# A change to a kernel

A Trainium2 kernel in raw Bass for eight cores. Each change is traced through the code before it is run; then its result is given, and at the end why.

## The inputs

From the reference program:

~~~python
D_MODEL = 1024
BATCH = 16
SEQ = 2048
DEPTH = 1
D_MIX = D_MODEL
D_CONV = D_MIX // 2
CONV_WIDTH = 31
D_POOL = D_MIX - D_CONV
POOL_WINDOWS = (2, 4, 8, 16)
POOL_GROUPS = len(POOL_WINDOWS)
POOL_GROUP_DIM = D_POOL // POOL_GROUPS
D_IN = 2 * D_CONV + D_POOL
N_MEM = 256
XATTN_HEADS = 4
XATTN_HEAD_DIM = D_MODEL // XATTN_HEADS
D_FF = 2816
FFN_CONV_WIDTH = 3
EPS = 1e-6
def setup_inputs(seed: int = 0) -> dict:
    key = jax.random.key(seed)
    ks = jax.random.split(key, 24)
    f32 = jnp.float32
    def nrm(k, shape, scale):
        return jax.random.normal(k, shape, f32) * scale
    def gain(k, shape):
        return 1.0 + 0.05 * jax.random.normal(k, shape, f32)
    L = DEPTH
    return {
        "x": jax.random.normal(ks[0], (BATCH, SEQ, D_MODEL), f32),
        "mem": jax.random.normal(ks[1], (BATCH, N_MEM, D_MODEL), f32),
        "norm_mix_g": gain(ks[2], (L, D_MODEL)),
        "w_in": nrm(ks[3], (L, D_MODEL, D_IN), D_MODEL ** -0.5),
        "conv_dw_w": nrm(ks[4], (L, CONV_WIDTH, D_CONV), CONV_WIDTH ** -0.5),
        "conv_dw_b": nrm(ks[5], (L, D_CONV), 0.02),
        "conv_ln_g": gain(ks[6], (L, D_CONV)),
        "conv_ln_b": nrm(ks[7], (L, D_CONV), 0.02),
        "pool_w": nrm(ks[8], (L, POOL_GROUPS, POOL_GROUP_DIM, POOL_GROUP_DIM), POOL_GROUP_DIM ** -0.5),
        "pool_scale": gain(ks[9], (L, D_POOL)),
        "w_out": nrm(ks[10], (L, D_MIX, D_MODEL), D_MIX ** -0.5),
        "norm_xattn_g": gain(ks[11], (L, D_MODEL)),
        "norm_mem_g": gain(ks[12], (L, D_MODEL)),
        "w_q": nrm(ks[13], (L, D_MODEL, D_MODEL), D_MODEL ** -0.5),
        "w_kv": nrm(ks[14], (L, D_MODEL, 2 * D_MODEL), D_MODEL ** -0.5),
        "w_o": nrm(ks[15], (L, D_MODEL, D_MODEL), D_MODEL ** -0.5),
        "norm_ffn_g": gain(ks[16], (L, D_MODEL)),
        "w_up": nrm(ks[17], (L, D_MODEL, 2 * D_FF), D_MODEL ** -0.5),
        "ffn_dw_w": nrm(ks[18], (L, FFN_CONV_WIDTH, 2 * D_FF), FFN_CONV_WIDTH ** -0.5),
        "ffn_dw_b": nrm(ks[19], (L, 2 * D_FF), 0.02),
        "w_down": nrm(ks[20], (L, D_FF, D_MODEL), D_FF ** -0.5),
        "norm_final_g": gain(ks[21], (D_MODEL,)),
    }
~~~

## The kernel

This version passes the check below. Parts that the changes do not touch are left out, as marked.

~~~python
import numpy as np
from contextlib import ExitStack
import concourse.bass as bass
import concourse.mybir as mybir
from concourse.bass_utils import run_bass_kernel_spmd
F32 = mybir.dt.float32
BF16 = mybir.dt.bfloat16
I32 = mybir.dt.int32
AF = mybir.ActivationFunctionType
ALU = mybir.AluOpType
AX = mybir.AxisListType
NCORES = 8
NSEQ = 2
D = 1024
KD = 8
SEQ = 2048
BT = 512
NB = NSEQ * SEQ // BT
BPS = SEQ // BT
NTILE = NB * 4
NMEM = 256
DFF = 2816
NFF = DFF // 128
CW = 31
NJ = 9
EPS = 1e-6
WRING = 6
DOWN_AT = (1, 4, 7, 10, 13, 16, 19, 21)
T3_AT = (8, 11, 14, 17)
V_GMIX, V_GX, V_GMEM, V_GFFN = 0, 8, 16, 24
V_CB, V_LNG, V_LNB, V_PSC = 32, 48, 64, 80
V_FW = 84
V_FB = V_FW + 44 * 3
V_CW = V_FB + 44
V_N = V_CW + 16 * NJ * 4
class Sig:
    def __init__(self, sem, table, first):
        self.sem = sem
        self.n = 0
        self.table = table
        self.first = first
    def ev(self, key, by=1):
        self.n += by
        self.table[key] = self.n
        return self.sem, by
    def at(self, key):
        return self.sem, (self.table.get(key, 1) if self.first else self.table[key])
def build_program():
    tables = {}
    emit_program(tables, True)
    return emit_program(tables, False)
def emit_program(tables, first):
    nc = bass.Bass("TRN2", target_bir_lowering=False)
    dx = nc.dram_tensor("x", [NSEQ, SEQ, D], F32, kind="ExternalInput").ap()
    dmem = nc.dram_tensor("mem", [NSEQ, NMEM, D], F32, kind="ExternalInput").ap()
    dvec = nc.dram_tensor("vecs", [128, V_N], F32, kind="ExternalInput").ap()
    dgfin = nc.dram_tensor("gfinb", [128, D], F32, kind="ExternalInput").ap()
    dw_in = nc.dram_tensor("w_in", [128, 12, KD, 128], F32, kind="ExternalInput").ap()
    dpoolw = nc.dram_tensor("pool_w", [128, 4, 128], F32, kind="ExternalInput").ap()
    dw_out = nc.dram_tensor("w_out", [128, KD, D], F32, kind="ExternalInput").ap()
    dw_qt = nc.dram_tensor("w_qt", [128, KD, D], F32, kind="ExternalInput").ap()
    dw_k = nc.dram_tensor("w_k", [128, KD, D], F32, kind="ExternalInput").ap()
    dw_v = nc.dram_tensor("w_v", [128, KD, D], F32, kind="ExternalInput").ap()
    dw_o = nc.dram_tensor("w_o", [128, KD, D], F32, kind="ExternalInput").ap()
    dw_up = nc.dram_tensor("w_up", [NFF * 128, 2 * D], F32, kind="ExternalInput").ap()
    dw_down = nc.dram_tensor("w_down", [128, NFF, D], F32, kind="ExternalInput").ap()
    dx1 = nc.dram_tensor("x1", [NSEQ, SEQ, D], F32, kind="Internal").ap()
    dx2 = nc.dram_tensor("x2", [NSEQ, SEQ, D], F32, kind="Internal").ap()
    dwub = nc.dram_tensor("wub", [NFF * 128, 2 * D], BF16, kind="Internal").ap()
    dout = nc.dram_tensor("out", [NSEQ, SEQ, D], F32, kind="ExternalOutput").ap()
    with ExitStack() as st:
# ... lines 72 to 74 left out
        def alloc(shape, dt, at):
            sz = 2 if dt == BF16 else 4
            for s_ in shape[1:]:
                sz *= s_
            off = at[0]
            at[0] += (sz + 31) // 32 * 32
            assert at[0] <= top, ("SBUF overflow", at[0] - top)
            nalloc[0] += 1
            return nc.alloc_sbuf_tensor_at("t%d" % nalloc[0], list(shape), dt, offset=off)
# ... lines 84 to 86 left out
        vecs = alloc([128, V_N], F32, cur)
        gx16 = alloc([128, KD], F32, cur)
        invc = alloc([128, 4, 4, 4], F32, cur)
        fH = alloc([128, 2, 44, 2], F32, cur)
# ... lines 91 to 106 left out
        w_in = alloc([128, 12, KD, 128], BF16, o)
        hT = alloc([128, 2, KD, BT], BF16, o)
        th = alloc([128, 2, BT], F32, o)
        glT = alloc([128, 4, BT], BF16, o)
        xin = alloc([128, 4, D], F32, o)
        upT = alloc([128, 4, 4, 132], F32, o)
        tmp = alloc([128, 2, 4, 132], F32, o)
        identf = tmp[:, 0, :, :].rearrange("p a b -> p (a b)")[:, 0:128]
        mask = tmp[:, 1, 0, 0:32]
        lst = alloc([128, 4, 128], F32, o)
        assert o[0] <= C0
        o = [C0]
        convw = alloc([128, 16, NJ * 4, 32], BF16, o)
        Z = alloc([128, 2, 16, 136], BF16, o)
# ... lines 121 to 133 left out
        KT = alloc([128, KD, BT], BF16, o)
        A = alloc([128, 2, KD, D], BF16, o)
# ... lines 136 to 139 left out
        VT = alloc([128, KD, BT], BF16, o)
        o = [F0]
        VW = alloc([128, 2, KD, D], BF16, o)
# ... lines 143 to 148 left out
        o = [C0]
        wdn = alloc([128, NFF, D], BF16, o)
        assert o[0] <= F0
        o = [F0]
        act1 = alloc([128, NFF, BT], BF16, o)
        Ub = alloc([128, 2, 2, 514], F32, o)
        assert o[0] <= G0
        o = [G0]
        wup = alloc([128, WRING, KD, 2, 128], BF16, o)
        P = alloc([128, 2, 4, NMEM], BF16, o)
        PT = alloc([128, 2, KD, 128], BF16, o)
        gfinb = alloc([128, D], F32, [G0 + 24576])
        actT = [act0, act1]
        ptb = [st.enter_context(nc.psum_tensor("ptb%d" % i, [128, 1024], BF16)) for i in range(2)]
        pmb = [st.enter_context(nc.psum_tensor("pmb%d" % i, [128, 512], F32)) for i in range(6)]
        def sig(name):
            return Sig(st.enter_context(nc.semaphore("s_" + name)), tables.setdefault(name, {}), first)
        cst, cwd, cwv, dgx = sig("cst"), sig("cwd"), sig("cwv"), sig("dgx")
        d_vec, d_pw, d_gf = sig("d_vec"), sig("d_pw"), sig("d_gf")
        d_win = [sig("d_win%d" % i) for i in range(6)]
        d_wout, d_wk, d_wqt, d_wv, d_wo, d_wdn = sig("d_wout"), sig("d_wk"), sig("d_wqt"), sig("d_wv"), sig("d_wo"), sig("d_wdn")
        d_wub = sig("d_wub")
        d_xin = [sig("d_xin%d" % i) for i in range(4)]
        d_xr = [sig("d_xr%d" % i) for i in range(4)]
        d_st = [sig("d_st%d" % i) for i in range(4)]
        d_xb = [sig("d_xb%d" % i) for i in range(8)]
        d_sb = [sig("d_sb%d" % i) for i in range(8)]
        d_wup = [sig("d_wup%d" % i) for i in range(WRING)]
        d_Z, d_y = [sig("d_Z0"), sig("d_Z1")], sig("d_y")
        nr, sq, rv, hn, tr, te = sig("nr"), sig("sq"), sig("rv"), sig("hn"), sig("tr"), sig("te")
        m_gate, th_, m_val, glu, m_pool, ucp = sig("m_gate"), sig("th"), sig("m_val"), sig("glu"), sig("m_pool"), sig("ucp")
        ptree, pled, zhal, uhal = sig("ptree"), sig("pled"), sig("zhal"), sig("uhal")
        m_conv, hc_, hsq_, lred, m_stat, lsm = sig("m_conv"), sig("hc"), sig("hsq"), sig("lred"), sig("m_stat"), sig("lsm")
        lap, lap2, yln, m_pp, psc, m_wout, xw = sig("lap"), sig("lap2"), sig("yln"), sig("m_pp"), sig("psc"), sig("m_wout"), sig("xw")
        m_k, kte, m_a, ate, m_vt, vte, m_vw, vwe = [sig(n) for n in ("m_k", "kte", "m_a", "ate", "m_vt", "vte", "m_vw", "vwe")]
        kted, ated, vted, vwed = [sig(n) for n in ("kted", "ated", "vted", "vwed")]
        m_s, smax, sneg, pex, srec, psl, m_pt, pte, m_o, xo = [sig(n) for n in ("m_s", "smax", "sneg", "pex", "srec", "psl", "m_pt", "pte", "m_o", "xo")]
        m_up, fhs, fu, fa, fc1, fc2, fsi, fgt, m_dn, xd, fin = [sig(n) for n in ("m_up", "fhs", "fu", "fa", "fc1", "fc2", "fsi", "fgt", "m_dn", "xd", "fin")]
        PB = {}
        TB = {}
        def vcol(c0, n=1):
            return vecs[:, c0:c0 + n]
        def rcol(ph, t):
            return ("mix", "att", "ffn", "fin").index(ph) * 32 + t if ph != "mem" else 128 + t
        def mix_rows(d, b, i):
            r0 = (b % BPS) * BT
            return d[b // BPS, r0:r0 + BT, :].rearrange("(m p) n -> p m n", p=4)[i]
        def rows(d, t):
            r0 = (t % (SEQ // 128)) * 128
            return d[t // (SEQ // 128), r0:r0 + 128, :]
        def tensor(e):
# ... lines 200 to 202 left out
            def bank(key, sg, done):
                i = ring[0] % 6
                ring[0] += 1
                if i in hold:
                    e.wait_ge(*hold[i][0].at(hold[i][1]))
                hold[i] = (sg, done)
                PB[key] = pmb[i]
                return pmb[i]
            def tbank(key, sg):
                i = ring[1] % 2
                ring[1] += 1
                if i in thold:
                    e.wait_ge(*thold[i][0].at(thold[i][1]))
                thold[i] = (sg, key)
                TB[key] = ptb[i]
                return ptb[i]
            def mms(out, pairs):
                n = len(pairs)
                for i, (l, r) in enumerate(pairs):
                    ins = e.matmul(out, lhsT=l, rhs=r, start=(i == 0), stop=(i == n - 1))
                return ins
            def transposes(ph, t):
                key = (ph, t)
                e.wait_ge(*hn.at(key))
                tb = tbank(key, te)
                for k in range(KD):
                    ins = e.transpose(out=tb[:, k * 128:(k + 1) * 128], in_=hb[:, t % 2, k * 128:(k + 1) * 128], identity=ident[:])
                ins.then_inc(*tr.ev(key))
            def stage1(b):
                e.wait_ge(*te.at(("mix", b * 4 + 3)))
                h = hT[:, b % 2]
                for c in range(4):
                    if b == 0:
                        e.wait_ge(*d_win[c].at(0))
                    bk = bank(("gate", b, c), th_, (b, c))
                    mms(bk[:], [(w_in[:, 2 * c, k, :], h[:, k, :]) for k in range(KD)]).then_inc(*m_gate.ev((b, c)))
                    bk = bank(("val", b, c), glu, (b, c))
                    mms(bk[:], [(w_in[:, 2 * c + 1, k, :], h[:, k, :]) for k in range(KD)]).then_inc(*m_val.ev((b, c)))
                    if b + 1 < NB:
                        transposes("mix", (b + 1) * 4 + c)
                for g in range(4):
                    if b == 0 and g % 2 == 0:
                        e.wait_ge(*d_win[4 + g // 2].at(0))
                    bk = bank(("pool", b, g), ucp, (b, g))
                    mms(bk[:], [(w_in[:, 8 + g, k, :], h[:, k, :]) for k in range(KD)]).then_inc(*m_pool.ev((b, g)))
            def poolproj(b):
                if b == 0:
                    e.wait_ge(*d_pw.at(0))
                for g in range(4):
                    e.wait_ge(*pled.at((b, g)))
                    bk = bank(("pp", b, g), psc, (b, g))
                    mms(bk[:], [(poolw[:, g, :], plT[b % 2][:, g, :])]).then_inc(*m_pp.ev((b, g)))
            def conv(b):
                if b == 0:
                    e.wait_ge(*cwd.at("all"))
                    e.wait_ge(*cwv.at("all"))
                e.wait_ge(*d_Z[b % 2].at(b))
                e.wait_ge(*zhal.at(b))
                for q in range(4):
                    bk = bank(("conv", b, q), hc_, (b, q))
                    for k in range(4):
                        ct = q * 4 + k
                        for j in range(NJ):
                            ins = e.matmul(bk[:, k * 128:(k + 1) * 128], lhsT=convw[:, ct, j * 4:(j + 1) * 4, :].rearrange("p q c -> p (q c)"),
                                           rhs=Z[:, b % 2, ct, 8 - j:136 - j], start=(j == 0), stop=(j == NJ - 1))
                    ins.then_inc(*m_conv.ev((b, q)))
            def stat(b):
                e.wait_ge(*lred.at((b, 1)))
                bk = bank(("stat", b), lsm, (b, 2))
                e.matmul(bk[:, 0:256], lhsT=blk[:], rhs=lsum[:].rearrange("p a m -> p (a m)"), start=True, stop=True).then_inc(*m_stat.ev(b))
            def wout(b, g):
                if g == 0:
                    if b == 0:
                        e.wait_ge(*d_wout.at(0))
                    e.wait_ge(*psc.at((b, 3)))
                    e.wait_ge(*d_y.at(b))
                i, hf = g // 2, g % 2
                bk = bank(("wout", b, g), xw, (b, g))
                mms(bk[:], [(yT[:, k, i * 128:(i + 1) * 128], w_out[:, k, hf * 512:(hf + 1) * 512]) for k in range(KD)]).then_inc(*m_wout.ev((b, g)))
            def keys():
                e.wait_ge(*te.at(("mem", 3)))
                e.wait_ge(*d_wk.at(0))
                for c in range(KD):
                    bk = bank(("k", c), kted if c % 2 else kte, c)
                    mms(bk[:], [(wk[:, k, c * 128:(c + 1) * 128], memT[:, k, :]) for k in range(KD)]).then_inc(*m_k.ev(c))
            def fold_q():
                e.wait_ge(*d_wqt.at(0))
                for h in range(4):
                    e.wait_ge(*kte.at(2 * h))
                    e.wait_ge(*kted.at(2 * h + 1))
                    for k in range(KD):
                        bk = bank(("a", h, k), ated if k % 2 else ate, (h, k))
                        mms(bk[:], [(wqt[:, 2 * h + cc, k * 128:(k + 1) * 128], KT[:, 2 * h + cc, :]) for cc in range(2)]).then_inc(*m_a.ev((h, k)))
            def values():
                e.wait_ge(*d_wv.at(0))
                for c in range(KD):
                    bk = bank(("vt", c), vted if c % 2 else vte, c)
                    mms(bk[:], [(wv[:, k, c * 128:(c + 1) * 128], memT[:, k, :]) for k in range(KD)]).then_inc(*m_vt.ev(c))
            def fold_o():
                e.wait_ge(*d_wo.at(0))
                e.wait_ge(*vte.at(6))
                e.wait_ge(*vted.at(7))
                for s in range(2):
                    for kk in range(KD):
                        h, kc = kk // 2, kk % 2
                        for hf in range(2):
                            bk = bank(("vw", s, kk, hf), vwed if hf else vwe, (s, kk))
                            mms(bk[:], [(VT[:, 2 * h + cc, s * 256 + kc * 128:s * 256 + (kc + 1) * 128], wo[:, 2 * h + cc, hf * 512:(hf + 1) * 512])
                                        for cc in range(2)]).then_inc(*m_vw.ev((s, kk, hf)))
            def scores(t):
                b, i = t // 4, t % 4
                s = b // BPS
                if t == 0:
                    e.wait_ge(*ate.at((3, 6)))
                    e.wait_ge(*ated.at((3, 7)))
                e.wait_ge(*te.at(("att", t)))
                for hf in range(2):
                    bk = bank(("s", t, hf), pex, (t, 2 * hf + 1))
                    mms(bk[:], [(hT2[:, b % 2, k, i * 128:(i + 1) * 128], A[:, s, k, hf * 512:(hf + 1) * 512]) for k in range(KD)]).then_inc(*m_s.ev((t, hf)))
            def probs_t(t):
                e.wait_ge(*psl.at(t))
                tb = tbank(("pt", t), pte)
                for kk in range(KD):
                    h, kc = kk // 2, kk % 2
                    ins = e.transpose(out=tb[:, kk * 128:(kk + 1) * 128], in_=P[:, t % 2, h, kc * 128:(kc + 1) * 128], identity=ident[:])
                ins.then_inc(*m_pt.ev(t))
            def att_out(t):
                s = t // (NTILE // 2)
                if t == 0:
                    e.wait_ge(*vwe.at((1, 7)))
                    e.wait_ge(*vwed.at((1, 7)))
                e.wait_ge(*pte.at(("pt", t)))
                for hf in range(2):
                    bk = bank(("o", t, hf), xo, (t, hf))
                    mms(bk[:], [(PT[:, t % 2, kk, :], VW[:, s, kk, hf * 512:(hf + 1) * 512]) for kk in range(KD)]).then_inc(*m_o.ev((t, hf)))
            def up(b, j):
                n = b * NFF + j
                e.wait_ge(*d_wup[n % WRING].at(n))
                for xi in range(2):
                    bk = bank(("up", b, j, xi), fa, (b, j, xi))
                    mms(bk[:], [(wup[:, n % WRING, k, xi, :], hT2[:, b % 2, k, :]) for k in range(KD)]).then_inc(*m_up.ev((b, j, xi)))
            def down(b, g):
                if g == 0:
                    if b == 0:
                        e.wait_ge(*d_wdn.at(0))
                    e.wait_ge(*fgt.at((b, NFF - 1)))
                i, hf = g // 2, g % 2
                bk = bank(("dn", b, g), xd, (b, g))
                mms(bk[:], [(actT[b % 2][:, j, i * 128:(i + 1) * 128], wdn[:, j, hf * 512:(hf + 1) * 512]) for j in range(NFF)]).then_inc(*m_dn.ev((b, g)))
            e.wait_ge(*cst.at("all"))
            for i in range(4):
                transposes("mix", i)
# ... lines 355 to 398 left out
        def scalar(e):
            hblast = {}
            jklast = []
            def square(ph, t, src):
                c = rcol(ph, t)
                if jklast:
                    e.wait_ge(*sq.at(jklast.pop()))
                e.activation(out=jk[:], in_=src, func=AF.Square, scale=1.0 / 32.0, accum_out=ssb[:, c:c + 1]).then_inc(*sq.ev((ph, t)))
                jklast.append((ph, t))
            def normed(ph, t, src):
                c = rcol(ph, t)
                e.wait_ge(*rv.at((ph, t)))
                if t % 2 in hblast:
                    e.wait_ge(*tr.at(hblast[t % 2]))
                e.activation(out=hb[:, t % 2, :], in_=src, func=AF.Copy, scale=rstd[:, c:c + 1]).then_inc(*hn.ev((ph, t)))
                hblast[t % 2] = (ph, t)
            def tanh(b, c):
                if c >= 2 or b:
                    e.wait_ge(*glu.at((b, c - 2) if c >= 2 else (b - 1, c + 2)))
                e.wait_ge(*m_gate.at((b, c)))
                e.activation(out=th[:, c % 2, :], in_=PB["gate", b, c][:], func=AF.Tanh, scale=0.5).then_inc(*th_.ev((b, c)))
            def upool(b, g):
                e.wait_ge(*m_pool.at((b, g)))
                if b:
                    e.wait_ge(*pled.at((b - 1, g)))
                    e.wait_ge(*uhal.at(b))
                e.copy(out=upT[:, g, :, 4:132], in_=PB["pool", b, g][:].rearrange("p (a m) -> p a m", a=4)).then_inc(*ucp.ev((b, g)))
            def conv_sq(b, h):
                e.wait_ge(*hc_.at((b, 2 * h + 1)))
                if b:
                    e.wait_ge(*lred.at((b - 1, 1)))
                e.activation(out=hsq[:, 8 * h:8 * h + 8, :], in_=hc[:, 8 * h:8 * h + 8, :], func=AF.Square).then_inc(*hsq_.ev((b, h)))
            def pscale(b):
                if b:
                    e.wait_ge(*m_wout.at((b - 1, 7)))
                for g in range(4):
                    e.wait_ge(*m_pp.at((b, g)))
                    e.activation(out=yT[:, 4 + g, :], in_=PB["pp", b, g][:], func=AF.Copy, scale=vcol(V_PSC + g)).then_inc(*psc.ev((b, g)))
            def silu(b):
                if b:
                    e.wait_ge(*d_y.at(b - 1))
                for ct in range(16):
                    if ct % 8 == 0:
                        e.wait_ge(*lap2.at((b, ct // 8)))
                    ins = e.activation(out=ysl[:, ct, :], in_=hc[:, ct, :], func=AF.Silu, scale=vcol(V_LNG + ct), bias=vcol(V_LNB + ct))
                    if ct % 4 == 3:
                        ins.then_inc(*yln.ev((b, ct // 4)))
            def exps(t):
                for h in range(4):
                    if h == 0:
                        e.wait_ge(*sneg.at(t))
                        if t >= 2:
                            e.wait_ge(*m_pt.at(t - 2))
                        if t >= 4:
                            e.wait_ge(*srec.at(t - 4))
                    e.activation(out=P[:, t % 2, h, :], in_=PB["s", t, h // 2][:, (h % 2) * 256:(h % 2) * 256 + 256], func=AF.Exp,
                                 bias=smx[:, t % 4, h:h + 1], accum_out=ssm[:, t % 4, h:h + 1]).then_inc(*pex.ev((t, h)))
            def probs_out(t):
                e.wait_ge(*m_pt.at(t))
                if t >= 2:
                    e.wait_ge(*m_o.at((t - 2, 1)))
                e.copy(out=PT[:, t % 2].rearrange("p k q -> p (k q)"), in_=TB["pt", t][:]).then_inc(*pte.ev(("pt", t)))
            def up_out(b, j, xi):
# ... lines 462 to 464 left out
                U = Ub[:, n % 2, xi, :]
                key = (b, j, xi)
                if n >= 2:
                    e.wait_ge(*fgt.at(((n - 2) // NFF, (n - 2) % NFF)))
                    e.wait_ge(*fc2.at(((n - 2) // NFF, (n - 2) % NFF, xi)))
                e.wait_ge(*m_up.at(key))
                if b % BPS != BPS - 1:
                    e.copy(out=fH[:, (b + 1) % 2, ch, :], in_=bk[:, 510:512]).then_inc(*fhs.ev((b, ch)))
                if b % BPS == 0:
                    e.activation(out=U[:, 0:2], in_=vecs[:, 0:2], func=AF.Copy, scale=0.0)
                else:
                    e.wait_ge(*fhs.at((b - 1, ch)))
                    e.copy(out=U[:, 0:2], in_=fH[:, b % 2, ch, :])
                e.copy(out=U[:, 2:514], in_=bk[:]).then_inc(*fu.ev(key))
                e.activation(out=aGV[:, n % 2, xi, :], in_=bk[:], func=AF.Identity, scale=vcol(V_FW + ch * 3 + 2),
                             bias=vcol(V_FB + ch)).then_inc(*fa.ev(key))
            def gate_silu(n):
                b, j = n // NFF, n % NFF
                e.wait_ge(*fc2.at((b, j, 0)))
                e.activation(out=aGV[:, n % 2, 0, :], in_=aGV[:, n % 2, 0, :], func=AF.Silu).then_inc(*fsi.ev((b, j)))
            for b in range(2):
                for i in range(4):
                    t = b * 4 + i
                    e.wait_ge(*d_xin[i].at(("mix", t)))
                    square("mix", t, xin[:, i, :])
                if b == 0:
                    for i in range(4):
                        normed("mix", i, xin[:, i, :])
            e.wait_ge(*d_vec.at(0))
            for it in range(NB + 2):
                for c in range(4):
                    if it + 1 < NB:
                        normed("mix", (it + 1) * 4 + c, xin[:, c, :])
                    if it < NB:
                        tanh(it, c)
                for g in range(4):
                    if it < NB:
                        upool(it, g)
                if it == NB:
                    for i in range(4):
                        normed("mem", i, xin[:, i, :])
                if 1 <= it <= NB:
                    conv_sq(it - 1, 0)
                    conv_sq(it - 1, 1)
                for i in range(4):
                    if it + 2 < NB:
                        e.wait_ge(*d_xin[i].at(("mix", (it + 2) * 4 + i)))
                        square("mix", (it + 2) * 4 + i, xin[:, i, :])
                    elif it + 2 == NB:
                        e.wait_ge(*d_xin[i].at(("mem", i)))
                        square("mem", i, xin[:, i, :])
                if 1 <= it <= NB:
                    pscale(it - 1)
                    silu(it - 1)
            for c in range(0, KD, 2):
                e.wait_ge(*m_k.at(c))
                e.copy(out=KT[:, c, :], in_=PB["k", c][:]).then_inc(*kte.ev(c))
            e.wait_ge(*dgx.at(0))
            for h in range(4):
                for k in range(0, KD, 2):
                    e.wait_ge(*m_a.at((h, k)))
                    e.activation(out=A[:, :, k, h * 256:(h + 1) * 256], in_=PB["a", h, k][:].rearrange("p (s n) -> p s n", s=2),
                                 func=AF.Copy, scale=gx16[:, k:k + 1]).then_inc(*ate.ev((h, k)))
            for c in range(0, KD, 2):
                e.wait_ge(*m_vt.at(c))
# ... lines 530 to 536 left out
            for t in range(5):
                e.wait_ge(*d_xb[t].at(("att", t)))
                square("att", t, xb[:, t, :])
            for t in range(4):
                normed("att", t, xb[:, t, :])
            for t in range(NTILE):
                exps(t)
                if t + 4 < NTILE:
                    normed("att", t + 4, xb[:, (t + 4) % 8, :])
                if t + 5 < NTILE:
                    e.wait_ge(*d_xb[(t + 5) % 8].at(("att", t + 5)))
                    square("att", t + 5, xb[:, (t + 5) % 8, :])
                probs_out(t)
            for i in range(4):
                e.wait_ge(*d_xb[i].at(("ffn", i)))
                square("ffn", i, xb[:, i, :])
            for i in range(4):
                normed("ffn", i, xb[:, i, :])
            for b in range(NB):
                for j in range(NFF):
# ... lines 557 to 561 left out
                    if b + 1 < NB:
                        if j in (2, 3, 4, 5):
                            t = (b + 1) * 4 + j - 2
                            e.wait_ge(*d_xb[t % 4].at(("ffn", t)))
                            square("ffn", t, xb[:, t % 4, :])
                        if j + 1 in T3_AT:
                            t = (b + 1) * 4 + T3_AT.index(j + 1)
                            normed("ffn", t, xb[:, t % 4, :])
                    if b and j in DOWN_AT and DOWN_AT.index(j) % 2:
                        i = DOWN_AT.index(j) // 2
                        e.wait_ge(*xd.at((b - 1, 2 * i + 1)))
                        square("fin", (b - 1) * 4 + i, xb[:, 4 + i, :])
            gate_silu(NB * NFF - 1)
            for i in range(4):
                e.wait_ge(*xd.at((NB - 1, 2 * i + 1)))
                square("fin", (NB - 1) * 4 + i, xb[:, 4 + i, :])
        def vector(e):
            def rsqrt(key, x, y, t):
                e.tensor_scalar(out=x, in0=x, scalar1=0.0, scalar2=EPS, op0=ALU.max, op1=ALU.add).then_inc(*nr.ev((key, "x")))
                e.wait_ge(*nr.at((key, "x")))
                e.tensor_scalar(out=t.bitcast(I32), in0=x.bitcast(I32), scalar1=1, scalar2=None, op0=ALU.logical_shift_right).then_inc(*nr.ev((key, "half")))
                e.wait_ge(*nr.at((key, "half")))
                e.tensor_scalar(out=y.bitcast(I32), in0=t.bitcast(I32), scalar1=-1, scalar2=0x5F3759DF, op0=ALU.mult, op1=ALU.add).then_inc(*nr.ev((key, "seed")))
                e.wait_ge(*nr.at((key, "seed")))
                for i in range(3):
                    e.tensor_tensor(out=t, in0=y, in1=y, op=ALU.mult).then_inc(*nr.ev((key, i, "yy")))
                    e.wait_ge(*nr.at((key, i, "yy")))
                    e.scalar_tensor_tensor(out=t, in0=t, scalar=-0.5, in1=x, op0=ALU.mult, op1=ALU.mult).then_inc(*nr.ev((key, i, "xyy")))
                    e.wait_ge(*nr.at((key, i, "xyy")))
                    ins = e.scalar_tensor_tensor(out=y, in0=t, scalar=1.5, in1=y, op0=ALU.add, op1=ALU.mult)
# ... lines 592 to 594 left out
                return ins
            def root(ph, t0, n):
                c = rcol(ph, t0)
                e.wait_ge(*sq.at((ph, t0 + n - 1)))
                rsqrt((ph, t0), ssb[:, c:c + n], rstd[:, c:c + n], nrt[:, c:c + n]).then_inc(*rv.ev((ph, t0)))
                for i in range(1, n):
                    rv.table[ph, t0 + i] = rv.table[ph, t0]
            def evict(ph, t, dst, gcol):
                e.wait_ge(*tr.at((ph, t)))
                src = TB[ph, t][:].rearrange("p (k t) -> p k t", k=KD)
                if gcol is None:
                    e.tensor_copy(dst, src).then_inc(*te.ev((ph, t)))
                else:
                    e.tensor_tensor(out=dst, in0=src, in1=vecs[:, gcol:gcol + KD].unsqueeze(2).to_broadcast([128, KD, 128]),
                                    op=ALU.mult).then_inc(*te.ev((ph, t)))
            def table(ct):
                e.tensor_tensor(out=convw[:, ct], in0=mask.unsqueeze(1).to_broadcast([128, NJ * 4, 32]),
                                in1=vcol(V_CW + ct * NJ * 4, NJ * 4).unsqueeze(2).to_broadcast([128, NJ * 4, 32]),
                                op=ALU.mult).then_inc(*cwv.ev(ct if ct < 15 else "all"))
            def glu_out(b, c):
                e.wait_ge(*th_.at((b, c)))
                e.wait_ge(*m_val.at((b, c)))
                if b and c == 0:
                    e.wait_ge(*d_Z[(b - 1) % 2].at(b - 1))
                e.scalar_tensor_tensor(out=glT[:, c, :], in0=th[:, c % 2, :], scalar=1.0, in1=PB["val", b, c][:],
                                       op0=ALU.add, op1=ALU.mult).then_inc(*glu.ev((b, c)))
            def conv_out(b, q):
                e.wait_ge(*m_conv.at((b, q)))
                if b:
                    e.wait_ge(*yln.at((b - 1, q)))
                e.tensor_tensor(out=hc[:, q * 4:q * 4 + 4, :], in0=PB["conv", b, q][:].rearrange("p (k m) -> p k m", k=4),
                                in1=vcol(V_CB + q * 4, 4).unsqueeze(2).to_broadcast([128, 4, 128]), op=ALU.add).then_inc(*hc_.ev((b, q)))
            def reduce(b, a):
                if a == 0:
                    e.wait_ge(*hc_.at((b, 3)))
                    if b:
                        e.wait_ge(*m_stat.at(b - 1))
                else:
                    e.wait_ge(*hsq_.at((b, 1)))
                src = hsq if a else hc
                e.tensor_reduce(out=lsum[:, a, :], in_=src[:].rearrange("p c m -> p m c"), axis=AX.X, op=ALU.add).then_inc(*lred.ev((b, a)))
            def lnstat(b, step):
                bk = PB["stat", b]
                if step == 0:
# ... lines 639 to 642 left out
                    e.wait_ge(*lsm.at((b, 0)))
                    e.tensor_tensor(out=lst[:, 1, :], in0=lst[:, 0, :], in1=lst[:, 0, :], op=ALU.mult).then_inc(*lsm.ev((b, 1)))
                else:
                    e.wait_ge(*lsm.at((b, 1)))
                    e.tensor_tensor(out=lst[:, 1, :], in0=bk[:, 128:256], in1=lst[:, 1, :], op=ALU.subtract).then_inc(*lsm.ev((b, 2)))
                    e.wait_ge(*lsm.at((b, 2)))
                    rsqrt(("ln", b), lst[:, 1, :], lst[:, 2, :], lst[:, 3, :]).then_inc(*lsm.ev((b, 3)))
            def lnapply(b, h):
                v = hc[:, 8 * h:8 * h + 8, :]
                e.tensor_tensor(out=v, in0=v, in1=lst[:, 0, :].unsqueeze(1).to_broadcast([128, 8, 128]), op=ALU.subtract).then_inc(*lap.ev((b, h)))
                e.wait_ge(*lap.at((b, h)))
                e.wait_ge(*lsm.at((b, 3)))
                e.tensor_tensor(out=v, in0=v, in1=lst[:, 2, :].unsqueeze(1).to_broadcast([128, 8, 128]), op=ALU.mult).then_inc(*lap2.ev((b, h)))
            def add(sg, done, key, dst):
                e.wait_ge(*sg.at(key[1:]))
                e.tensor_tensor(out=dst, in0=PB[key][:], in1=dst, op=ALU.add).then_inc(*done.ev(key[1:]))
            def wout_add(b, g):
                i, hf = g // 2, g % 2
                if hf == 0:
                    e.wait_ge(*d_xr[i].at((b, i)))
                add(m_wout, xw, ("wout", b, g), xr[:, i, hf * 512:(hf + 1) * 512])
            def softmax(t):
                for hf in range(2):
                    e.wait_ge(*m_s.at((t, hf)))
                    if t >= 4 and hf == 0:
                        e.wait_ge(*pex.at((t - 4, 3)))
                    e.tensor_reduce(out=smx[:, t % 4, 2 * hf:2 * hf + 2], in_=PB["s", t, hf][:].rearrange("p (h n) -> p h n", h=2),
                                    axis=AX.X, op=ALU.max, negate=True).then_inc(*(sneg if hf else smax).ev(t))
            def probs_scale(t):
                e.wait_ge(*pex.at((t, 3)))
                e.reciprocal(out=ssm[:, t % 4, :], in_=ssm[:, t % 4, :]).then_inc(*srec.ev(t))
                e.wait_ge(*srec.at(t))
                for h in range(4):
                    ins = e.tensor_scalar(out=P[:, t % 2, h, :], in0=P[:, t % 2, h, :], scalar1=ssm[:, t % 4, h:h + 1], scalar2=None, op0=ALU.mult)
                ins.then_inc(*psl.ev(t))
            def att_add(t):
                for hf in range(2):
                    add(m_o, xo, ("o", t, hf), xb[:, t % 8, hf * 512:(hf + 1) * 512])
            def taps(b, j, xi):
                n = b * NFF + j
                ch = j + xi * NFF
                a = aGV[:, n % 2, xi, :]
                U = Ub[:, n % 2, xi, :]
                key = (b, j, xi)
                e.wait_ge(*fa.at(key))
                e.scalar_tensor_tensor(out=a, in0=U[:, 1:513], scalar=vcol(V_FW + ch * 3 + 1), in1=a,
                                       op0=ALU.mult, op1=ALU.add).then_inc(*fc1.ev(key))
                e.wait_ge(*fc1.at(key))
                e.scalar_tensor_tensor(out=a, in0=U[:, 0:512], scalar=vcol(V_FW + ch * 3 + 0), in1=a,
                                       op0=ALU.mult, op1=ALU.add).then_inc(*fc2.ev(key))
            def gate_mul(n):
                b, j = n // NFF, n % NFF
                if b >= 2 and j == 0:
                    e.wait_ge(*m_dn.at((b - 2, 7)))
                e.wait_ge(*fc2.at((b, j, 1)))
                e.wait_ge(*fsi.at((b, j)))
                e.tensor_tensor(out=actT[b % 2][:, j, :], in0=aGV[:, n % 2, 0, :], in1=aGV[:, n % 2, 1, :], op=ALU.mult).then_inc(*fgt.ev((b, j)))
            def down_add(b, g):
                i, hf = g // 2, g % 2
                if hf == 0:
                    e.wait_ge(*d_xb[4 + i].at(("res", b * 4 + i)))
                add(m_dn, xd, ("dn", b, g), xb[:, 4 + i, hf * 512:(hf + 1) * 512])
            def final(b, i):
                t = b * 4 + i
                root("fin", t, 1)
                if t == 0:
                    e.wait_ge(*d_gf.at(0))
                e.wait_ge(*rv.at(("fin", t)))
                c = rcol("fin", t)
                e.scalar_tensor_tensor(out=xb[:, 4 + i, :], in0=xb[:, 4 + i, :], scalar=rstd[:, c:c + 1], in1=gfinb[:],
                                       op0=ALU.mult, op1=ALU.mult).then_inc(*fin.ev((b, i)))
            e.wait_ge(*d_vec.at(0))
            e.wait_ge(*cst.at("all"))
            e.tensor_scalar(out=gx16[:], in0=vcol(V_GX, KD), scalar1=1.0 / 16.0, scalar2=None, op0=ALU.mult).then_inc(*dgx.ev(0))
            e.wait_ge(*cst.at("mask"))
            for b in range(2):
                root("mix", b * 4, 4)
                if b == 0:
                    for i in range(4):
                        evict("mix", i, hT[:, 0, :, i * 128:(i + 1) * 128], V_GMIX)
            for it in range(NB + 2):
                if it < NB:
                    for c in range(4):
                        glu_out(it, c)
                        if it == 0:
                            table(8 + 2 * c)
                            table(9 + 2 * c)
                        if it + 1 < NB:
                            evict("mix", (it + 1) * 4 + c, hT[:, (it + 1) % 2, :, c * 128:(c + 1) * 128], V_GMIX)
                if it == NB:
                    for i in range(4):
                        evict("mem", i, memT[:, :, i * 128:(i + 1) * 128], V_GMEM)
                if 1 <= it <= NB:
                    for q in range(4):
                        conv_out(it - 1, q)
                    reduce(it - 1, 0)
                if it == NB + 1:
                    for c in range(1, KD, 2):
                        e.wait_ge(*m_k.at(c))
                        e.tensor_copy(KT[:, c, :], PB["k", c][:]).then_inc(*kted.ev(c))
                for g in range(8):
                    if it >= 2:
                        wout_add(it - 2, g)
                    if 1 <= it <= NB:
                        if g == 1:
                            reduce(it - 1, 1)
                        if g == 4:
# ... lines 750 to 756 left out
                if it + 2 < NB:
                    root("mix", (it + 2) * 4, 4)
                elif it + 2 == NB:
                    root("mem", 0, 4)
            for h in range(4):
                for k in range(1, KD, 2):
                    e.wait_ge(*m_a.at((h, k)))
                    e.tensor_scalar(out=A[:, :, k, h * 256:(h + 1) * 256], in0=PB["a", h, k][:].rearrange("p (s n) -> p s n", s=2),
                                    scalar1=gx16[:, k:k + 1], scalar2=None, op0=ALU.mult).then_inc(*ated.ev((h, k)))
            for c in range(1, KD, 2):
                e.wait_ge(*m_vt.at(c))
# ... lines 768 to 774 left out
            for t in range(5):
                root("att", t, 1)
            for t in range(4):
                evict("att", t, hT2[:, 0, :, t * 128:(t + 1) * 128], None)
            softmax(0)
            for t in range(NTILE):
# ... lines 781 to 785 left out
                if t + 4 < NTILE:
                    b, i = (t + 4) // 4, t % 4
                    evict("att", t + 4, hT2[:, b % 2, :, i * 128:(i + 1) * 128], None)
                if t + 5 < NTILE:
                    root("att", t + 5, 1)
            att_add(NTILE - 1)
            for i in range(4):
                root("ffn", i, 1)
            for i in range(4):
                evict("ffn", i, hT2[:, 0, :, i * 128:(i + 1) * 128], V_GFFN)
            for b in range(NB):
                for j in range(NFF):
# ... lines 798 to 819 left out
        def gpsimd(e):
            def tree(b):
                for g in range(4):
# ... lines 823 to 827 left out
                    if g or b:
                        e.wait_ge(*pled.at((b, g - 1) if g else (b - 1, 3)))
                    a, z = tmp[:, 0], tmp[:, 1]
                    e.tensor_tensor(out=a[:, 1:4, :], in0=u[:, 1:4, :], in1=u[:, 0:3, :], op=ALU.add)
# ... lines 832 to 838 left out
                    for lvl in range(2, g + 1):
# ... lines 840 to 843 left out
                        a, z = z, a
                    head = 4 if b % BPS == 0 else 0
                    e.tensor_scalar(out=z[:, :, 4 + head:132], in0=a[:, :, 4 + head:132], scalar1=1.0 / w, scalar2=None, op0=ALU.mult)
                    if head:
                        e.tensor_tensor(out=z[:, :, 4:8], in0=a[:, :, 4:8], in1=invc[:, g], op=ALU.mult)
                    e.engine_nop().then_inc(*ptree.ev((b, g, "mean")))
                    e.wait_ge(*ptree.at((b, g, "mean")))
# ... lines 851 to 860 left out
            def halo(b):
                if b >= 2:
                    e.wait_ge(*m_conv.at((b - 2, 3)))
                if b % BPS == 0:
                    e.memset(Z[:, b % 2, :, 0:8], 0.0).then_inc(*zhal.ev(b))
                else:
                    e.wait_ge(*d_Z[(b - 1) % 2].at(b - 1))
                    e.tensor_copy(Z[:, b % 2, :, 0:8], Z[:, (b - 1) % 2, :, 128:136]).then_inc(*zhal.ev(b))
            def load_win(i):
                e.dma_start(out=w_in[:, 2 * i:2 * i + 2], in_=dw_in[:, 2 * i:2 * i + 2]).then_inc(*d_win[i].ev(0, 16))
            load_win(0)
            e.memset(identf, 0.0).then_inc(*cst.ev("zero"))
            e.wait_ge(*cst.at("zero"))
            e.affine_select(out=identf, in_=identf, compare_op=ALU.not_equal, fill=1.0, base=0, pattern=[[-1, 128]],
                            channel_multiplier=1).then_inc(*cst.ev("sel"))
            e.wait_ge(*cst.at("sel"))
            e.tensor_copy(ident[:], identf).then_inc(*cst.ev("ident"))
            load_win(1)
            e.memset(blk[:], 0.0).then_inc(*cst.ev("blk0"))
            e.wait_ge(*cst.at("blk0"))
            for p in range(4):
                e.memset(blk[p * 32:(p + 1) * 32, p * 32:(p + 1) * 32], 1.0 / 512.0).then_inc(*cst.ev(("blk", p) if p < 3 else "all"))
                e.wait_ge(*cst.at(("blk", p) if p < 3 else "all"))
            load_win(2)
            e.tensor_tensor(out=mask, in0=identf[:, 0:32], in1=identf[:, 32:64], op=ALU.add).then_inc(*cst.ev("m0"))
            e.wait_ge(*cst.at("m0"))
            e.tensor_tensor(out=mask, in0=mask, in1=identf[:, 64:96], op=ALU.add).then_inc(*cst.ev("m1"))
            e.wait_ge(*cst.at("m1"))
            e.tensor_tensor(out=mask, in0=mask, in1=identf[:, 96:128], op=ALU.add).then_inc(*cst.ev("m2"))
            e.wait_ge(*cst.at("m2"))
            e.tensor_scalar(out=mask, in0=mask, scalar1=0.5, scalar2=None, op0=ALU.mult).then_inc(*cst.ev("mask"))
            for i in range(3, 6):
                load_win(i)
            e.dma_start(out=poolw[:], in_=dpoolw).then_inc(*d_pw.ev(0, 16))
            e.dma_start(out=w_out[:], in_=dw_out).then_inc(*d_wout.ev(0, 16))
            e.wait_ge(*cst.at("mask"))
            e.wait_ge(*d_vec.at(0))
            for ct in range(8):
                e.tensor_tensor(out=convw[:, ct], in0=mask.unsqueeze(1).to_broadcast([128, NJ * 4, 32]),
                                in1=vcol(V_CW + ct * NJ * 4, NJ * 4).unsqueeze(2).to_broadcast([128, NJ * 4, 32]),
                                op=ALU.mult).then_inc(*cwd.ev(ct if ct < 7 else "all"))
            e.memset(upT[:, :, :, 0:4], 0.0).then_inc(*uhal.ev(0))
            for g in range(4):
                w = 2 << g
                e.memset(invc[:, g], 1.0 / w).then_inc(*cst.ev(("invc", g)))
                e.wait_ge(*cst.at(("invc", g)))
                for t in range(w - 1):
                    ins = e.memset(invc[:, g, t % 4, t // 4:t // 4 + 1], 1.0 / (t + 1))
                ins.then_inc(*cst.ev(("head", g)))
            e.wait_ge(*cst.at(("head", 3)))
            e.wait_ge(*cwv.at("all"))
            e.wait_ge(*cwd.at("all"))
            for it in range(NB):
                tree(it)
                halo(it)
# ... lines 916 to 926 left out
        def sync(e):
            def load_mix(b, i):
                e.dma_start(out=xin[:, i, :], in_=mix_rows(dx, b, i)).then_inc(*d_xin[i].ev(("mix", b * 4 + i), 16))
            def load_wup(n):
                j = n % NFF
                e.dma_start(out=wup[:, n % WRING].rearrange("p k x c -> p (k x c)"), in_=dwub[j * 128:(j + 1) * 128]).then_inc(*d_wup[n % WRING].ev(n, 16))
            def load_att(t):
                if t >= 8:
                    e.wait_ge(*d_sb[t % 8].at(t - 8))
                for i in range(4):
                    if t % 4 == 0:
                        e.wait_ge(*d_st[i].at((t // 4, i)))
                e.dma_start(out=xb[:, t % 8, :], in_=rows(dx1, t)).then_inc(*d_xb[t % 8].ev(("att", t), 16))
            def load_ffn(t):
                e.wait_ge(*d_sb[t % 8].at(t))
                if t >= 4:
                    e.wait_ge(*hn.at(("ffn", t - 4)))
                else:
                    e.wait_ge(*d_sb[t].at(24 + t))
                e.dma_start(out=xb[:, t % 4, :], in_=rows(dx2, t)).then_inc(*d_xb[t % 4].ev(("ffn", t), 16))
            def load_res(b, i):
                e.wait_ge(*d_sb[4 + i].at(("out", b - 1) if b else 28 + i))
                e.dma_start(out=xb[:, 4 + i, :], in_=rows(dx2, b * 4 + i)).then_inc(*d_xb[4 + i].ev(("res", b * 4 + i), 16))
            def store_out(b, i):
                e.wait_ge(*fin.at((b, i)))
                e.dma_start(out=rows(dout, b * 4 + i), in_=xb[:, 4 + i, :]).then_inc(*d_sb[4 + i].ev(("out", b), 16))
            for i in range(4):
                load_mix(0, i)
            e.dma_start(out=vecs[:], in_=dvec).then_inc(*d_vec.ev(0, 16))
            for i in range(4):
                e.wait_ge(*hn.at(("mix", i)))
                load_mix(1, i)
            for it in range(NB + 2):
                for i in range(4):
                    if it + 2 < NB:
                        e.wait_ge(*hn.at(("mix", (it + 1) * 4 + i)))
                        load_mix(it + 2, i)
                    elif it + 2 == NB:
                        e.wait_ge(*hn.at(("mix", (NB - 1) * 4 + i)))
                        e.dma_start(out=xin[:, i, :], in_=dmem[i // 2, (i % 2) * 128:(i % 2) * 128 + 128, :]).then_inc(*d_xin[i].ev(("mem", i), 16))
                if it < NB:
                    e.wait_ge(*glu.at((it, 3)))
                    if it >= 2:
                        e.wait_ge(*m_conv.at((it - 2, 3)))
                        e.wait_ge(*zhal.at(it - 1))
                    for p in range(4):
                        for q in range(4):
# ... lines 974 to 1006 left out
            e.wait_ge(*m_pt.at(NTILE - 1))
            e.dma_start(out=gfinb[:], in_=dgfin).then_inc(*d_gf.ev(0, 16))
            for i in range(4):
                load_res(0, i)
# ... lines 1011 to 1043 left out
    def fm(v, n):
        return np.asarray(v, np.float32).reshape(n, 128).T
    def quarters(v):
        a = np.asarray(v, np.float32).reshape(4, 4, 32).transpose(2, 1, 0).reshape(32, 16)
        return np.concatenate([a] * 4, axis=0)
    def rows128(w):
        w = np.asarray(w, np.float32)
        return f(w.reshape(-1, 128, w.shape[1]).transpose(1, 0, 2))
# ... lines 1052 to 1101 left out
~~~

## The check

Each version is built for the chip and then run in the instruction-level simulator with its race detector on. The run must end, and the outputs must be finite and agree with the reference within bounds. A version can fail by a data race, a semaphore race, a deadlock, NaN or inf, wrong values, a read of memory that it has not written, or a refusal by the build. The simulator fills memory that was never written with NaN and refuses most reads of bytes that still belong to an earlier tile. The race detector takes semaphore waits and drains, with what follows from them, as order. Queue order serves between TensorE's matmuls and transposes, except in the row-tile case below; on another engine it does not order a compute instruction's write after an earlier compute instruction's read, whatever the distance. It also counts as data races, when nothing orders them, two engines on one PSUM bank and 32-partition quadrant, reads included; two matmuls from different row tiles of one tiling mode into one bank and quadrant; and two Pool instructions in which different Q7 cores both read or both write the same 16 partitions, the cores being counted from each operand's start partition. A wait on an engine's compute instruction covers its earlier compute instructions. Most reads of SBUF or PSUM bytes last written under another tensor's name are refused, padding included.

## Change 1, to the kernel above

~~~diff
--- before.py
+++ after.py
@@ -164,7 +164,7 @@
         def sig(name):
             return Sig(st.enter_context(nc.semaphore("s_" + name)), tables.setdefault(name, {}), first)
         cst, cwd, cwv, dgx = sig("cst"), sig("cwd"), sig("cwv"), sig("dgx")
-        d_vec, d_pw, d_gf = sig("d_vec"), sig("d_pw"), sig("d_gf")
+        d_vec, d_gain, d_pw, d_gf = sig("d_vec"), sig("d_gain"), sig("d_pw"), sig("d_gf")
         d_win = [sig("d_win%d" % i) for i in range(6)]
         d_wout, d_wk, d_wqt, d_wv, d_wo, d_wdn = sig("d_wout"), sig("d_wk"), sig("d_wqt"), sig("d_wv"), sig("d_wo"), sig("d_wdn")
         d_wub = sig("d_wub")
@@ -238,13 +238,13 @@
                     mms(bk[:], [(w_in[:, 2 * c, k, :], h[:, k, :]) for k in range(KD)]).then_inc(*m_gate.ev((b, c)))
                     bk = bank(("val", b, c), glu, (b, c))
                     mms(bk[:], [(w_in[:, 2 * c + 1, k, :], h[:, k, :]) for k in range(KD)]).then_inc(*m_val.ev((b, c)))
-                    if b + 1 < NB:
-                        transposes("mix", (b + 1) * 4 + c)
                 for g in range(4):
                     if b == 0 and g % 2 == 0:
                         e.wait_ge(*d_win[4 + g // 2].at(0))
                     bk = bank(("pool", b, g), ucp, (b, g))
                     mms(bk[:], [(w_in[:, 8 + g, k, :], h[:, k, :]) for k in range(KD)]).then_inc(*m_pool.ev((b, g)))
+                    if b + 1 < NB:
+                        transposes("mix", (b + 1) * 4 + g)
             def poolproj(b):
                 if b == 0:
                     e.wait_ge(*d_pw.at(0))
@@ -482,23 +482,22 @@
                 b, j = n // NFF, n % NFF
                 e.wait_ge(*fc2.at((b, j, 0)))
                 e.activation(out=aGV[:, n % 2, 0, :], in_=aGV[:, n % 2, 0, :], func=AF.Silu).then_inc(*fsi.ev((b, j)))
-            for b in range(2):
-                for i in range(4):
-                    t = b * 4 + i
-                    e.wait_ge(*d_xin[i].at(("mix", t)))
-                    square("mix", t, xin[:, i, :])
-                if b == 0:
-                    for i in range(4):
-                        normed("mix", i, xin[:, i, :])
+            for t in range(8):
+                e.wait_ge(*d_xin[t % 4].at(("mix", t)))
+                square("mix", t, xin[:, t % 4, :])
+                if 1 <= t <= 3:
+                    normed("mix", t - 1, xin[:, t - 1, :])
+                if t == 3:
+                    normed("mix", 3, xin[:, 3, :])
+            e.wait_ge(*d_gain.at(0))
             e.wait_ge(*d_vec.at(0))
             for it in range(NB + 2):
-                for c in range(4):
-                    if it + 1 < NB:
-                        normed("mix", (it + 1) * 4 + c, xin[:, c, :])
-                    if it < NB:
+                if it < NB:
+                    for c in range(4):
                         tanh(it, c)
-                for g in range(4):
-                    if it < NB:
+                    for g in range(4):
+                        if it + 1 < NB:
+                            normed("mix", (it + 1) * 4 + g, xin[:, g, :])
                         upool(it, g)
                 if it == NB:
                     for i in range(4):
@@ -711,15 +710,17 @@
                 c = rcol("fin", t)
                 e.scalar_tensor_tensor(out=xb[:, 4 + i, :], in0=xb[:, 4 + i, :], scalar=rstd[:, c:c + 1], in1=gfinb[:],
                                        op0=ALU.mult, op1=ALU.mult).then_inc(*fin.ev((b, i)))
+            for i in range(4):
+                root("mix", i, 1)
+                if i == 0:
+                    e.wait_ge(*d_gain.at(0))
+                    e.wait_ge(*cst.at("mask"))
+                else:
+                    evict("mix", i - 1, hT[:, 0, :, (i - 1) * 128:i * 128], V_GMIX)
+            evict("mix", 3, hT[:, 0, :, 384:512], V_GMIX)
+            e.tensor_scalar(out=gx16[:], in0=vcol(V_GX, KD), scalar1=1.0 / 16.0, scalar2=None, op0=ALU.mult).then_inc(*dgx.ev(0))
             e.wait_ge(*d_vec.at(0))
-            e.wait_ge(*cst.at("all"))
-            e.tensor_scalar(out=gx16[:], in0=vcol(V_GX, KD), scalar1=1.0 / 16.0, scalar2=None, op0=ALU.mult).then_inc(*dgx.ev(0))
-            e.wait_ge(*cst.at("mask"))
-            for b in range(2):
-                root("mix", b * 4, 4)
-                if b == 0:
-                    for i in range(4):
-                        evict("mix", i, hT[:, 0, :, i * 128:(i + 1) * 128], V_GMIX)
+            root("mix", 4, 4)
             for it in range(NB + 2):
                 if it < NB:
                     for c in range(4):
@@ -727,8 +728,9 @@
                         if it == 0:
                             table(8 + 2 * c)
                             table(9 + 2 * c)
-                        if it + 1 < NB:
-                            evict("mix", (it + 1) * 4 + c, hT[:, (it + 1) % 2, :, c * 128:(c + 1) * 128], V_GMIX)
+                    if it + 1 < NB:
+                        for i in range(4):
+                            evict("mix", (it + 1) * 4 + i, hT[:, (it + 1) % 2, :, i * 128:(i + 1) * 128], V_GMIX)
                 if it == NB:
                     for i in range(4):
                         evict("mem", i, memT[:, :, i * 128:(i + 1) * 128], V_GMEM)
@@ -891,9 +893,10 @@
             e.tensor_scalar(out=mask, in0=mask, scalar1=0.5, scalar2=None, op0=ALU.mult).then_inc(*cst.ev("mask"))
             for i in range(3, 6):
                 load_win(i)
+            e.wait_ge(*cst.at("mask"))
+            e.wait_ge(*rv.at(("mix", 3)))
             e.dma_start(out=poolw[:], in_=dpoolw).then_inc(*d_pw.ev(0, 16))
             e.dma_start(out=w_out[:], in_=dw_out).then_inc(*d_wout.ev(0, 16))
-            e.wait_ge(*cst.at("mask"))
             e.wait_ge(*d_vec.at(0))
             for ct in range(8):
                 e.tensor_tensor(out=convw[:, ct], in0=mask.unsqueeze(1).to_broadcast([128, NJ * 4, 32]),
@@ -950,9 +953,11 @@
             def store_out(b, i):
                 e.wait_ge(*fin.at((b, i)))
                 e.dma_start(out=rows(dout, b * 4 + i), in_=xb[:, 4 + i, :]).then_inc(*d_sb[4 + i].ev(("out", b), 16))
-            for i in range(4):
+            load_mix(0, 0)
+            e.dma_start(out=vecs[:, 0:V_FW], in_=dvec[:, 0:V_FW]).then_inc(*d_gain.ev(0, 16))
+            for i in range(1, 4):
                 load_mix(0, i)
-            e.dma_start(out=vecs[:], in_=dvec).then_inc(*d_vec.ev(0, 16))
+            e.dma_start(out=vecs[:, V_FW:V_N], in_=dvec[:, V_FW:V_N]).then_inc(*d_vec.ev(0, 16))
             for i in range(4):
                 e.wait_ge(*hn.at(("mix", i)))
                 load_mix(1, i)
~~~

### Trace

1. The diff, in order.
 - Signals: `d_gain` is added.
 - `stage1`: `transposes("mix", (b+1)*4+c)` moves from the gate/val loop to the pool loop.
 - Scalar prologue: squares and norms interleave, with a `d_gain` wait added. In the main loop `normed` moves from before `tanh` to before `upool`.
 - Vector prologue: four `root("mix", i, 1)` replace one of width 4, evictions interleave, `gx16` moves down, `cst "all"` is dropped. In the main loop the mix evictions come after all four `glu_out`.
 - Pool: the mask wait moves up and `rv(mix,3)` is awaited before `poolw` and `w_out`.
 - Sync: `vecs` is loaded in two DMAs, columns 0:84 and 84:V_N.

2. Build. Named semaphores come to about 120 with the new one, against the 256 on the core, of which some are reserved. `vecs` slices of a float32 tensor from a float32 source need no cast, so the SP queue may carry them. The one-column operands of `root` are `[128,1]` slices of `ssb`, `rstd` and `nrt`, the form already used for "att". Nothing illegal is added.

3. Split of `vecs`. V_FW = 84, so the first DMA covers V_GMIX, V_GX, V_GMEM, V_GFFN, V_CB, V_LNG, V_LNB and V_PSC (80–83). The second covers V_FW, V_FB and V_CW. Does any reader use 0:84 under `d_vec` alone? Scalar waits for both before its loop. Vector waits for `d_gain` at i == 0, before the first `evict`, and for `d_vec` before the loop. `gx16` reads columns 8:16, after the `d_gain` wait on its own engine. Pool prints only V_CW, after `d_vec`; it also awaits `rv(mix,3)`, which Vector raises after its own `d_gain` wait. Each DMA has its own semaphore and one increment of 16, so no partial counts mix.

4. Dropped `cst "all"` on Vector. That key covers `blk`, which Vector does not read. On Pool the order is zero, sel, ident, blk0, the blk pieces, all, m0, m1, m2, mask, so `cst.at("mask")` is a higher count on the same semaphore. The mask read in `table` stays behind it. The first `root` now precedes it and touches only `ssb`, `rstd` and `nrt`, after `sq(mix,0)`.

5. Prologue by hand.
 - Scalar: sq0, sq1, norm0, sq2, norm1, sq3, norm2, norm3, then sq4 to sq7.
 - Vector: root0, mask wait, root1, ev0, root2, ev1, root3, ev2, ev3, root(4..7).
 - norm0 needs root0, which needs sq0. ev0 needs tr0, hence hn0 and `cst "all"`. root2 needs sq2, which stands after norm0 only. ev1 needs hn1; norm1 needs root1. root3 needs sq3, which stands after norm1. ev2 needs norm2, hence root2 and tr0.
 - TensorE's third transpose reuses `ptb[0]` and waits for te0, which is ev0, before root2.
 - norm3 needs root3 and tr1; root3 precedes ev2 and ev3.
 - sq4 needs `load_mix(1,0)`, which needs hn0. The chain has a start at every link.

6. `rv` counts: roots 0–3 now give 1 to 4, and root(4..7) gives 5 with keys 5–7 copied by `rv.table[ph, t0 + i]`. All increments come from Vector in sequence. Pool's wait for 4 is met only by root3. root3 needs the mask on Pool, and Pool has already raised it there, so the new wait closes no loop. The loads behind it, `poolw` and `w_out`, are consumed under `d_pw` and `d_wout`.

7. `xin` and `hb` reuse in the prologue. `load_mix(1,i)` waits for `hn(mix,i)`, which stands after square i on Scalar, and a wait on an engine's compute instruction covers its earlier compute instructions. `hb[:, t % 2]` is rewritten at norm2 after tr0 and norm3 after tr1, by `hblast`. `jk` is guarded by the `sq` wait in `square`.

8. Steady order, trip it = 0. TensorE: g0 v0 … g3 v3, p0 T4 p1 T5 p2 T6 p3 T7. `ring` does not count transposes, so bank numbers are unchanged. p0 takes the bank of g1 (freed by `th_`), p1 that of v1 (`glu`), p2 that of g2, p3 that of v2. All these releases precede any eviction on Vector.
 - T4 needs norm4, which Scalar runs after tanh3, whose input g3 is already issued. T5 needs norm5, after upool0, which needs p0.
 - T6 needs te4 for `ptb[0]`: Vector evicts 4 after glu3, which needs v3. norm6 needs tr4. Everything lies earlier on its queue.
 - The eight `table` calls come before the evictions and need only mask and `d_vec`, so Pool's `cwv "all"` is met.

9. Could the new tie from `normed` to `upool` make a cycle at it = 2? norm(12+1) follows upool(2,0), which needs `pled(1,0)` and `uhal(2)`. tree(1) on Pool needs `ucp(1,·)` and stands after halo(0), a memset. A middle trip it = 5: tree(4) follows halo(3), which waits for `m_conv(1,3)` and `d_Z(2)`, both from earlier trips. Sync at trip it now awaits `hn((it+1)*4+3)`, hence upool(it,2), before issuing Z(it); nothing printed in tree(it-1) or halo(it-2) needs Z(it). Parts of `tree` and of the Pool and TensorE loops are left out; the printed waits show no return edge.

10. Vector's later evictions: conv_out(it-1) now stands behind transposes of stage1(it), as it already did. `conv_sq` on Scalar follows all four norms, so the evictions' inputs do not wait on it.

11. `hT` overwrite. Eviction at trip it writes half (it+1)%2, last read by stage1(it-1). It waits for `tr((it+1)*4+i)`, a TensorE instruction behind those matmuls, so the reads are covered. stage1(it+1) waits for `te((it+1)*4+3)`, the last of the four. Banks of `ptb` are released through `thold`; the Trainium skill's PSUM page makes two engines in one bank and quadrant a collision, and `tr` and `te` order write and read.

12. Last trips. At it = 7 there is no b + 1, so no norm, transpose or eviction, on all three engines alike (`it + 1 < NB`, `b + 1 < NB`). At it = NB the memory rows go through the unchanged block. `evict` uses `TB` by key, filled when TensorE's code is emitted, with the same keys.

13. Weighing. Arithmetic is unchanged: rsqrt per column gives the same numbers. The riskiest new access is Vector's first gain read in `evict("mix", 0, …)`, closed by `e.wait_ge(*d_gain.at(0))`; the riskiest new order is norms behind `upool`, whose printed waits point only to earlier trips. No fault was found, so a pass is the forecast, with the unseen lines as the remaining doubt.

Verdict before the run: it passes the check (chance of passing: 88 in 100).

### Result

The version passed the check. It also gave the right result on a Trainium2 chip.

## Why change 1 passed

A near version failed with a semaphore race:

~~~text
SemaphoreRace: DVE (I-15196) waits for semaphore $104 s_d_vec >= 16, which can be met by SP (I-22019) (incremented it to 16) and also by SP (I-22023) (incremented it to 32): on hardware the wait may pass after either.
~~~

From that version to this one:

~~~diff
--- before.py
+++ after.py
@@ -165,5 +165,5 @@
             return Sig(st.enter_context(nc.semaphore("s_" + name)), tables.setdefault(name, {}), first)
         cst, cwd, cwv, dgx = sig("cst"), sig("cwd"), sig("cwv"), sig("dgx")
-        d_vec, d_pw, d_gf = sig("d_vec"), sig("d_pw"), sig("d_gf")
+        d_vec, d_gain, d_pw, d_gf = sig("d_vec"), sig("d_gain"), sig("d_pw"), sig("d_gf")
         d_win = [sig("d_win%d" % i) for i in range(6)]
         d_wout, d_wk, d_wqt, d_wv, d_wo, d_wdn = sig("d_wout"), sig("d_wk"), sig("d_wqt"), sig("d_wv"), sig("d_wo"), sig("d_wdn")
@@ -490,6 +490,6 @@
                 if t == 3:
                     normed("mix", 3, xin[:, 3, :])
-            e.wait_ge(*d_vec.at("gains"))
-            e.wait_ge(*d_vec.at("all"))
+            e.wait_ge(*d_gain.at(0))
+            e.wait_ge(*d_vec.at(0))
             for it in range(NB + 2):
                 if it < NB:
@@ -714,5 +714,5 @@
                 root("mix", i, 1)
                 if i == 0:
-                    e.wait_ge(*d_vec.at("gains"))
+                    e.wait_ge(*d_gain.at(0))
                     e.wait_ge(*cst.at("mask"))
                 else:
@@ -720,5 +720,5 @@
             evict("mix", 3, hT[:, 0, :, 384:512], V_GMIX)
             e.tensor_scalar(out=gx16[:], in0=vcol(V_GX, KD), scalar1=1.0 / 16.0, scalar2=None, op0=ALU.mult).then_inc(*dgx.ev(0))
-            e.wait_ge(*d_vec.at("all"))
+            e.wait_ge(*d_vec.at(0))
             root("mix", 4, 4)
             for it in range(NB + 2):
@@ -898,5 +898,5 @@
             e.dma_start(out=poolw[:], in_=dpoolw).then_inc(*d_pw.ev(0, 16))
             e.dma_start(out=w_out[:], in_=dw_out).then_inc(*d_wout.ev(0, 16))
-            e.wait_ge(*d_vec.at("all"))
+            e.wait_ge(*d_vec.at(0))
             for ct in range(8):
                 e.tensor_tensor(out=convw[:, ct], in0=mask.unsqueeze(1).to_broadcast([128, NJ * 4, 32]),
@@ -955,8 +955,8 @@
                 e.dma_start(out=rows(dout, b * 4 + i), in_=xb[:, 4 + i, :]).then_inc(*d_sb[4 + i].ev(("out", b), 16))
             load_mix(0, 0)
-            e.dma_start(out=vecs[:, 0:V_FW], in_=dvec[:, 0:V_FW]).then_inc(*d_vec.ev("gains", 16))
+            e.dma_start(out=vecs[:, 0:V_FW], in_=dvec[:, 0:V_FW]).then_inc(*d_gain.ev(0, 16))
             for i in range(1, 4):
                 load_mix(0, i)
-            e.dma_start(out=vecs[:, V_FW:V_N], in_=dvec[:, V_FW:V_N]).then_inc(*d_vec.ev("all", 16))
+            e.dma_start(out=vecs[:, V_FW:V_N], in_=dvec[:, V_FW:V_N]).then_inc(*d_vec.ev(0, 16))
             for i in range(4):
                 e.wait_ge(*hn.at(("mix", i)))
~~~

The weakest place is the first gain read, `evict("mix", 0, …)` on Vector, which reads columns of `vecs[:, 0:V_FW]` while the load of `vecs[:, V_FW:V_N]` may also be in flight. `e.wait_ge(*d_gain.at(0))` keeps it right: `d_gain` gets one increment of 16, from the gains DMA alone, so 16 means that DMA has landed.

The near version put both DMAs on `d_vec`, with keys "gains" (16) and "all" (32). Its message names that Vector wait, `s_d_vec >= 16` at I-15196, and the two SP instructions that can meet it, I-22019 (to 16) and I-22023 (to 32). Both stand on SP with no wait between them for the first to finish.

The deciding rule is in the message: different increments can meet one wait. The Trainium skill's DMA page gives the mechanism: each DMA adds to the semaphore as its engines finish, so two in flight on one semaphore can fill the count before the first has landed, and its advice is one semaphore per in-flight slot. Whether the near version reads stale gains on a chip is not run. The passing version was run on one and gave the right result.

The trace in hindsight. Step 3 decided it: "Each DMA has its own semaphore and one increment of 16" is exactly what the near version lacks.

One incomplete step. Step 8 says the `table` calls "need only mask and d_vec". `table` has no wait of its own, but table(8 + 2 * c) and table(9 + 2 * c) stand behind `glu_out(0, c)`, which waits for `th_` and `m_val`, so Pool's `cwv` wait also depends on gate and value matmuls of the first trip. No cycle follows.

One false step. Step 13 says that the printed waits of `upool` "point only to earlier trips". `upool(it, g)` also waits for `m_pool` at `(it, g)`, a matmul of the same trip, as step 8 has it for upool0. The order still holds, because TensorE issues each pool matmul before the transpose whose norm stands behind that `upool`.

Step 2's "about 120" recounts to 120 exactly; the bank and `rv` counts hold. Step 9 rested partly on left-out lines of `tree`, Pool and TensorE; the pass settles its deadlock doubt for this build.

To carry over. When one load is split into two DMAs that may be in flight together and a reader waits for the first part alone, check that each part increments its own semaphore: a count of 16 on a shared one does not say which DMA landed.
